# Start-up load order and activation-table preloads, a shorter mLSTM output-gate chain, and gate-matrix batches interleaved with the PEER down-projection tiles

A Trainium2 kernel in raw Bass, reviewed for correctness before it was run.

## The reference

~~~python
import math
import jax, jax.numpy as jnp
from jax import lax
import numpy as np
D_MODEL = 1024
BATCH = 1
SEQ = 512
DEPTH = 1
N_META = 16
CHUNK = 64
PAD = CHUNK - N_META
M_HEADS = 4
R_HEADS = 4
HEAD_DIM = D_MODEL // (M_HEADS + R_HEADS)
M_WIDTH = M_HEADS * HEAD_DIM
R_WIDTH = R_HEADS * HEAD_DIM
MIX_WIDTH = M_WIDTH + R_WIDTH
PROJ_WIDTH = 4 * M_WIDTH + 4 * R_WIDTH + 2 * M_HEADS
PEER_HEADS = 8
PEER_KEYS = 128
PEER_EXPERTS = PEER_KEYS * PEER_KEYS
PEER_TOPK = 16
PEER_QDIM = 256
PEER_TOKEN_BLOCK = 256
ROPE_BASE = 10000.0
EPS = 1e-6
kernel_name = "hymba_mlstm_retnet_peer_block"
F32 = jnp.float32
def rmsnorm(x, w):
    xf = x.astype(F32)
    y = xf * lax.rsqrt(jnp.mean(xf * xf, axis=-1, keepdims=True) + EPS) * w.astype(F32)
    return y.astype(x.dtype)
def head_norm(x, w):
    H, d = x.shape[1], x.shape[3]
    mu = jnp.mean(x, axis=-1, keepdims=True)
    xc = x - mu
    var = jnp.mean(xc * xc, axis=-1, keepdims=True)
    return xc * lax.rsqrt(var + EPS) * w.astype(F32).reshape(1, H, 1, d)
def split_heads(t, n_heads):
    B, L, _ = t.shape
    return t.reshape(B, L, n_heads, -1).transpose(0, 2, 1, 3)
def merge_heads(t):
    B, H, L, d = t.shape
    return t.transpose(0, 2, 1, 3).reshape(B, L, H * d)
def to_chunks(t):
    B, H, L, d = t.shape
    return t.reshape(B, H, L // CHUNK, CHUNK, d)
def rotary(x, pos):
    half = x.shape[-1] // 2
    inv_freq = ROPE_BASE ** (-jnp.arange(half, dtype=F32) / half)
    ang = pos[:, None] * inv_freq[None, :]
    cos, sin = jnp.cos(ang), jnp.sin(ang)
    x1, x2 = x[..., :half], x[..., half:]
    return jnp.concatenate([x1 * cos - x2 * sin, x1 * sin + x2 * cos], axis=-1)
def mlstm_heads(q, k, v, i_pre, f_pre):
    B, H, N, C, dk = k.shape
    dv = v.shape[-1]
    k = k * (dk ** -0.5)
    log_f = jax.nn.log_sigmoid(f_pre)
    log_i = i_pre
    b = jnp.cumsum(log_f, axis=-1)
    g = b[..., -1]
    a = g[..., None] - b + log_i
    def step(carry, inp):
        c_st, n_st, m_st = carry
        k_c, v_c, a_c, g_c = inp
        m_new = jnp.maximum(g_c + m_st, jnp.max(a_c, axis=-1))
        decay = jnp.exp(g_c + m_st - m_new)
        w = jnp.exp(a_c - m_new[..., None])
        kw = k_c * w[..., None]
        c_new = decay[..., None, None] * c_st + jnp.einsum('bhjk,bhjv->bhkv', kw, v_c)
        n_new = decay[..., None] * n_st + jnp.sum(kw, axis=2)
        return (c_new, n_new, m_new), (c_st, n_st, m_st)
    init = (jnp.zeros((B, H, dk, dv), F32), jnp.zeros((B, H, dk), F32), jnp.zeros((B, H), F32))
    xs = (jnp.moveaxis(k, 2, 0), jnp.moveaxis(v, 2, 0), jnp.moveaxis(a, 2, 0), jnp.moveaxis(g, 2, 0))
    _, (c_prev, n_prev, m_prev) = lax.scan(step, init, xs)
    c_prev = jnp.moveaxis(c_prev, 0, 2)
    n_prev = jnp.moveaxis(n_prev, 0, 2)
    m_prev = jnp.moveaxis(m_prev, 0, 2)
    causal = jnp.tril(jnp.ones((C, C), dtype=bool))
    d_log = b[..., :, None] - b[..., None, :] + log_i[..., None, :]
    d_log = jnp.where(causal, d_log, -jnp.inf)
    inter_log = b + m_prev[..., None]
    m_t = jnp.maximum(inter_log, jnp.max(d_log, axis=-1))
    w_inter = jnp.exp(inter_log - m_t)
    s = jnp.einsum('bhncd,bhnjd->bhncj', q, k) * jnp.exp(d_log - m_t[..., None])
    num = (w_inter[..., None] * jnp.einsum('bhncd,bhndv->bhncv', q, c_prev)
           + jnp.einsum('bhncj,bhnjv->bhncv', s, v))
    den = w_inter * jnp.einsum('bhncd,bhnd->bhnc', q, n_prev) + jnp.sum(s, axis=-1)
    return num / jnp.maximum(jnp.abs(den), jnp.exp(-m_t))[..., None]
def retention_heads(q, k, v):
    B, H, N, C, dk = k.shape
    dv = v.shape[-1]
    k = k * (dk ** -0.5)
    log_gamma = jnp.log1p(-jnp.exp2(-5.0 - jnp.arange(H, dtype=F32)))
    idx = jnp.arange(C, dtype=F32)
    rel = idx[:, None] - idx[None, :]
    causal = rel >= 0
    decay_intra = jnp.where(causal, jnp.exp(log_gamma[:, None, None] * jnp.where(causal, rel, 0.0)), 0.0)
    decay_cross = jnp.exp(log_gamma[:, None] * (idx + 1.0))
    decay_state = jnp.exp(log_gamma[:, None] * (C - 1.0 - idx))
    decay_chunk = jnp.exp(log_gamma * C)
    kz = k * decay_state[None, :, None, :, None]
    def step(r_st, inp):
        k_c, v_c = inp
        r_new = decay_chunk[None, :, None, None] * r_st + jnp.einsum('bhjk,bhjv->bhkv', k_c, v_c)
        return r_new, r_st
    _, r_prev = lax.scan(step, jnp.zeros((B, H, dk, dv), F32), (jnp.moveaxis(kz, 2, 0), jnp.moveaxis(v, 2, 0)))
    r_prev = jnp.moveaxis(r_prev, 0, 2)
    s = jnp.einsum('bhncd,bhnjd->bhncj', q, k) * decay_intra[None, :, None]
    inner = jnp.einsum('bhncj,bhnjv->bhncv', s, v)
    cross = decay_cross[None, :, None, :, None] * jnp.einsum('bhncd,bhndv->bhncv', q, r_prev)
    return inner + cross
def mixer_sublayer(h, norm_w, w_in, gate_bias, m_norm_w, r_norm_w, w_out):
    B, L, _ = h.shape
    a = rmsnorm(h, norm_w)
    a = jnp.pad(a, ((0, 0), (PAD, 0), (0, 0)))
    Lp = L + PAD
    n_chunks = Lp // CHUNK
    proj = (a @ w_in).astype(F32)
    sizes = [M_WIDTH] * 4 + [R_WIDTH] * 4
    offsets = [int(o) for o in np.cumsum(sizes)]
    mq, mk, mv, mo, rq, rk, rv, rg, gates = jnp.split(proj, offsets, axis=-1)
    gates = gates + gate_bias.astype(F32)
    gates = gates.transpose(0, 2, 1).reshape(B, 2 * M_HEADS, n_chunks, CHUNK)
    i_pre, f_pre = gates[:, :M_HEADS], gates[:, M_HEADS:]
    h_m = mlstm_heads(to_chunks(split_heads(mq, M_HEADS)), to_chunks(split_heads(mk, M_HEADS)),
                      to_chunks(split_heads(mv, M_HEADS)), i_pre, f_pre)
    h_m = h_m.reshape(B, M_HEADS, Lp, HEAD_DIM)
    out_m = merge_heads(head_norm(jax.nn.sigmoid(split_heads(mo, M_HEADS)) * h_m, m_norm_w))
    pos = jnp.arange(Lp, dtype=F32) - PAD
    rq_h = rotary(split_heads(rq, R_HEADS), pos)
    rk_h = rotary(split_heads(rk, R_HEADS), pos)
    ret = retention_heads(to_chunks(rq_h), to_chunks(rk_h), to_chunks(split_heads(rv, R_HEADS)))
    ret = ret.reshape(B, R_HEADS, Lp, HEAD_DIM)
    out_r = merge_heads(jax.nn.silu(split_heads(rg, R_HEADS)) * head_norm(ret, r_norm_w))
    y = jnp.concatenate([out_m, out_r], axis=-1)[:, PAD:].astype(h.dtype)
    return y @ w_out
def peer_ffn(x, w_query, sub_keys, w_down, w_up):
    B, L, D = x.shape
    T = B * L
    TB = PEER_TOKEN_BLOCK
    n_blk = -(-T // TB)
    t = jnp.pad(x.reshape(T, D), ((0, n_blk * TB - T), (0, 0))).reshape(n_blk, TB, D)
    def block(xb):
        q = (xb @ w_query).astype(F32).reshape(TB, PEER_HEADS, 2, PEER_QDIM // 2)
        s = jnp.einsum('thpd,pnd->thpn', q, sub_keys.astype(F32))
        s1, i1 = lax.top_k(s[:, :, 0], PEER_TOPK)
        s2, i2 = lax.top_k(s[:, :, 1], PEER_TOPK)
        cand = (s1[..., :, None] + s2[..., None, :]).reshape(TB, PEER_HEADS, PEER_TOPK * PEER_TOPK)
        cidx = (i1[..., :, None] * PEER_KEYS + i2[..., None, :]).reshape(TB, PEER_HEADS, PEER_TOPK * PEER_TOPK)
        top, sel = lax.top_k(cand, PEER_TOPK)
        eidx = jnp.take_along_axis(cidx, sel, axis=-1)
        gate = jax.nn.softmax(top, axis=-1)
        u = jnp.take(w_down, eidx, axis=0)
        act = jax.nn.gelu(jnp.einsum('thkd,td->thk', u, xb).astype(F32), approximate=False)
        vv = jnp.take(w_up, eidx, axis=0)
        return jnp.einsum('thk,thkd->td', (gate * act).astype(xb.dtype), vv)
    out = lax.map(block, t).reshape(n_blk * TB, D)[:T]
    return out.reshape(B, L, D)
def setup_inputs(seed: int = 0) -> dict:
    key = jax.random.key(seed)
    ks = jax.random.split(key, 16)
    nrm = jax.random.normal
    x = nrm(ks[0], (BATCH, SEQ, D_MODEL), F32)
    meta_tokens = nrm(ks[1], (N_META, D_MODEL), F32)
    norm1_w = 1.0 + 0.01 * nrm(ks[2], (DEPTH, D_MODEL), F32)
    w_in = nrm(ks[3], (DEPTH, D_MODEL, PROJ_WIDTH), F32) * D_MODEL ** -0.5
    i_bias = 0.1 * nrm(ks[4], (DEPTH, M_HEADS), F32)
    f_bias = jnp.linspace(3.0, 6.0, M_HEADS, dtype=F32)[None, :] + 0.01 * nrm(ks[5], (DEPTH, M_HEADS), F32)
    gate_bias = jnp.concatenate([i_bias, f_bias], axis=-1)
    m_norm_w = 1.0 + 0.01 * nrm(ks[6], (DEPTH, M_WIDTH), F32)
    r_norm_w = 1.0 + 0.01 * nrm(ks[7], (DEPTH, R_WIDTH), F32)
    w_out = nrm(ks[8], (DEPTH, MIX_WIDTH, D_MODEL), F32) * MIX_WIDTH ** -0.5
    norm2_w = 1.0 + 0.01 * nrm(ks[9], (DEPTH, D_MODEL), F32)
    peer_w_query = nrm(ks[10], (DEPTH, D_MODEL, PEER_HEADS * PEER_QDIM), F32) * D_MODEL ** -0.5
    peer_sub_keys = nrm(ks[11], (DEPTH, 2, PEER_KEYS, PEER_QDIM // 2), F32) * (PEER_QDIM // 2) ** -0.5
    peer_w_down = nrm(ks[12], (DEPTH, PEER_EXPERTS, D_MODEL), F32) * D_MODEL ** -0.5
    peer_w_up = nrm(ks[13], (DEPTH, PEER_EXPERTS, D_MODEL), F32) * PEER_HEADS ** -0.5
    final_norm_w = 1.0 + 0.01 * nrm(ks[14], (D_MODEL,), F32)
    return {"x": x, "meta_tokens": meta_tokens, "norm1_w": norm1_w, "w_in": w_in,
            "gate_bias": gate_bias, "m_norm_w": m_norm_w, "r_norm_w": r_norm_w, "w_out": w_out,
            "norm2_w": norm2_w, "peer_w_query": peer_w_query, "peer_sub_keys": peer_sub_keys,
            "peer_w_down": peer_w_down, "peer_w_up": peer_w_up, "final_norm_w": final_norm_w}
def reference(x, meta_tokens, norm1_w, w_in, gate_bias, m_norm_w, r_norm_w, w_out, norm2_w,
              peer_w_query, peer_sub_keys, peer_w_down, peer_w_up, final_norm_w):
    B = x.shape[0]
    meta = jnp.broadcast_to(meta_tokens.astype(x.dtype)[None], (B, N_META, D_MODEL))
    h = jnp.concatenate([meta, x], axis=1)
    for l in range(DEPTH):
        h = h + mixer_sublayer(h, norm1_w[l], w_in[l], gate_bias[l], m_norm_w[l], r_norm_w[l], w_out[l])
        h = h + peer_ffn(rmsnorm(h, norm2_w[l]), peer_w_query[l], peer_sub_keys[l], peer_w_down[l], peer_w_up[l])
    return rmsnorm(h, final_norm_w)[:, N_META:]
_drawn_inputs = setup_inputs
def setup_inputs(seed=0):
    import zlib
    import numpy as np
    out = dict(_drawn_inputs(seed))
    spreads = {}
    factors = {'m_norm_w': 23.843, 'r_norm_w': 41.726, 'norm2_w': 21.29, 'final_norm_w': 33.123}
    for name, (base, spread) in spreads.items():
        noise = np.random.default_rng([zlib.crc32(name.encode()), seed]).standard_normal(out[name].shape)
        drawn = base * np.exp(spread * noise) if base else spread * noise
        out[name] = __import__('jax').numpy.asarray(drawn.astype(out[name].dtype))
    for name, factor in factors.items():
        out[name] = (out[name] * factor).astype(out[name].dtype)
    return out
~~~

## The kernel before

This version passed the check below.

Parts that the change does not touch are left out, as marked.

~~~python
import math
from contextlib import ExitStack
import concourse.bass as bass
from concourse import mybir
F32 = mybir.dt.float32
F32R = mybir.dt.float32r
F16 = mybir.dt.float16
U32 = mybir.dt.uint32
ALU = mybir.AluOpType
ACT = mybir.ActivationFunctionType
AX = mybir.AxisListType
P = 128
D = 1024
KD = D // P
SEQ = 512
META = 16
TOK = SEQ + META
TT = SEQ // P
MH, RH = 4, 4
NH = MH + RH
PH = 8
TOPK = 16
EPS = 1e-6
SCALE = P ** -0.5
GSCALE = 4096.0
B_OUT = 4 * NH
B_QUERY = B_OUT + KD
B_DOWN = B_QUERY + 2 * PH
B_UP = B_DOWN + P
B_END = B_UP + P
RING = 4
LEAD = 2
PRE = 4
PLAIN = 12
BUILD = 8
POST = P - PRE - TT * (PLAIN + BUILD)
BATCH = 4
PER_TILE = P // BATCH // BUILD
COLS = [SEQ - P * j for j in range(TT)]
S_AT = [sum(COLS[:j]) for j in range(TT + 1)]
S_WIDTH = S_AT[TT] + SEQ
T_COS, T_SIN, T_DEC = 0, TOK, 2 * TOK
T_SWAP = T_DEC + RH * TOK
T_ONE = T_SWAP + P
T_MEAN = T_ONE + P
T_SEL = T_MEAN + P
T_END = T_SEL + MH * P
def mixer_peer_kernel(nc, x, meta, w_blocks, w_gates, gate_bias, gains, final_gain, keys, ident_in, table_in, out):
    a_dram = nc.dram_tensor("act_scratch", (P, P, SEQ), F32, kind="Internal").ap()
    g_dram = nc.dram_tensor("gate_scratch", (P, P, SEQ), F32, kind="Internal").ap()
    ctx = ExitStack()
    with ctx:
        def sb(name, shape, dt=F32, scope=ctx):
            return scope.enter_context(nc.sbuf_tensor(name, shape, dt))
        def sem(name):
            return ctx.enter_context(nc.semaphore(name))
# ... lines 57 to 132 left out
            g_in = sb("g_in", [P, RING, SEQ], scope=region)
            ga = sb("ga", [P, 2, SEQ], scope=region)
            fgain = sb("fgain", [P, D], scope=region)
            junk2 = sb("junk2", [P, D], scope=region)
        ps = ctx.enter_context(nc.psum_tensor("ps", [P, 8, 512], F32))
        w_loaded = [sem(f"w_loaded{i}") for i in range(RING)]
        w_hi, w_lo, w_used = sem("w_hi"), sem("w_lo"), sem("w_used")
        x_loaded = [sem(f"x_loaded{i}") for i in range(TT + 1)]
        c_loaded = sem("c_loaded")
        nt_r, nt_xn, nt_tr, nt_f, nt_hi, nt_lo = (sem(n) for n in ("nt_r", "nt_xn", "nt_tr", "nt_f", "nt_hi", "nt_lo"))
        act_own, dve_own = sem("act_own"), sem("dve_own")
        wg_split_h, wg_split = sem("wg_split_h"), sem("wg_split")
        g_mm, g_an, g_ln, g_u, g_ut, g_ready = (sem(n) for n in ("g_mm", "g_an", "g_ln", "g_u", "g_ut", "g_ready"))
        pj_ev, s_done, p_done, pv_done, den_abs = (sem(n) for n in ("pj_ev", "s_done", "p_done", "pv_done", "den_abs"))
        x_ready, mean_done, xc_ready, sq_ready, var_done, rstd_done = (sem(n) for n in ("x_ready", "mean_done", "xc_ready", "sq_ready", "var_done", "rstd_done"))
        y_ready, y_hi, y_lo, o_exp = (sem(n) for n in ("y_ready", "y_hi", "y_lo", "o_exp"))
        vt_done, vt_ev, bc_done, d_done, masked, sw_done, rope_done = (sem(n) for n in ("vt_done", "vt_ev", "bc_done", "d_done", "masked", "sw_done", "rope_done"))
        mix_added = sem("mix_added")
        qx_ready, sc_done, sc_ev, sc_used = (sem(n) for n in ("qx_ready", "sc_done", "sc_ev", "sc_used"))
# ... lines 152 to 163 left out
        def _(sp):
# ... lines 165 to 171 left out
                    return
                if isinstance(q, int):
                    src = w_blocks[b, :, :]
                else:
                    src = w_blocks[bass.ds(b, 1), :, :].rearrange("o p n -> p (o n)")
                sp.wait_ge(w_lo, free)
                sp.dma_start(raw[:, u, :], src).then_inc(w_loaded[u], 16)
            for t in range(TT):
                sp.dma_start(acc[:, t, :], x[0, t * P:(t + 1) * P, :]).then_inc(x_loaded[t], 16)
            sp.dma_start(gain[:, :], gains).then_inc(c_loaded, 16)
            sp.dma_start(ident[:, :], ident_in).then_inc(c_loaded, 16)
            sp.dma_start(mt[:, :], meta).then_inc(x_loaded[TT], 16)
            sp.dma_start(wg[:, :], w_gates).then_inc(c_loaded, 16)
            sp.dma_start(gb[:, :], gate_bias).then_inc(c_loaded, 16)
            for u in range(RING):
                load_weights(0, u)
            sp.dma_start(table[:, :], table_in).then_inc(c_loaded, 16)
            sp.dma_start(keys_t[:, :, :], keys).then_inc(c_loaded, 16)
            with sp.Fori(1, (B_DOWN + PRE) // RING) as q:
                for u in range(RING):
                    load_weights(q, u)
            def store_act(q, u):
                n = known(q * RING + u)
                ready = known(q * RING + (u + 1))
                sp.wait_ge(a_ready, ready)
                if isinstance(q, int):
                    dst = a_dram[n, :, :]
# ... lines 199 to 209 left out
            with sp.Fori(0, TT) as r:
# ... lines 211 to 217 left out
                for part in range(4):
                    js = slice(part * 32, (part + 1) * 32)
                    if part == 0:
                        sp.wait_ge(g_ev, built)
                    sp.dma_start(g_view[:, js, bass.ds(col, P)], gchunk[:, js, :]).then_inc(chunk_free, 16)
            with sp.Fori(0, POST // RING) as i:
# ... lines 224 to 227 left out
            sp.dma_start(fgain[:, :], final_gain).then_inc(f_loaded, 16)
            def load_ag(q, u, first=False):
                n = known(q * RING + u)
                free = known(q * RING + (u - RING + 1))
# ... lines 232 to 255 left out
        def _(pool):
            def split_low(q, u):
                pool.wait_ge(w_hi, q * RING + (u + 1))
                nc.gpsimd.tensor_tensor(w_l[:, u, :], raw[:, u, :], w_h[:, u, :].bitcast(F32), ALU.subtract).then_inc(w_lo, 1)
            for b in range(LEAD):
                split_low(0, b)
# ... lines 262 to 273 left out
            for b in range(B_OUT + LEAD, B_OUT + RING):
                split_low(b // RING, b % RING)
            pool.wait_ge(w_used, B_OUT + 1)
            nc.gpsimd.iota(iota16[:, :], [[1, P]], base=0, channel_multiplier=0,
                           allow_small_or_imprecise_dtypes=True).then_inc(iota_ready, 1)
# ... lines 279 to 285 left out
        def _(act):
            own = [0]
            def link(ins):
                own[0] += 1
                ins.then_inc(act_own, 1)
                act.wait_ge(act_own, own[0])
            def split_high(q, u, first=False):
                act.wait_ge(w_loaded[u], q * 16 + 16)
                if not first:
                    act.wait_ge(w_used, q * RING + (u - RING + 1))
                nc.scalar.copy(w_h[:, u, :], raw[:, u, :]).then_inc(w_hi, 1)
            def high(b):
                split_high(b // RING, b % RING, first=b < RING)
            def inv_rms(src, n, scratch, ready, rows=P):
                link(nc.scalar.activation(scratch, src, ACT.Square, accum_out=sums[0:rows, n:n + 1]))
                link(nc.scalar.activation(sums[0:rows, n:n + 1], sums[0:rows, n:n + 1], ACT.Ln, bias=EPS, scale=1.0 / D))
                nc.scalar.activation(rstd[0:rows, n:n + 1], sums[0:rows, n:n + 1], ACT.Exp, scale=-0.5).then_inc(ready, 1)
            def high_xt(n):
                t = n if n <= TT else n - TT - 1
                cols = slice(t * P, t * P + P) if n != TT else slice(SEQ, TOK)
                width = P if n != TT else META
                act.wait_ge(nt_f, n + 1)
                nc.scalar.copy(xt_h[:, :, cols], ntmp[:, n % 2, :, 0:width]).then_inc(nt_hi, 1)
            for n in range(TT + 1):
                act.wait_ge(x_loaded[n], 16)
                src = acc[:, n, :] if n < TT else mt[:, :]
                rows = P if n < TT else META
                inv_rms(src, n, junk[0:rows, :], nt_r, rows)
                if n == 0:
                    act.wait_ge(c_loaded, 96)
                    nc.scalar.copy(wg_h[:, :], wg[:, :]).then_inc(wg_split_h, 1)
                if n >= 2:
                    high_xt(n - 2)
            high(0)
            high_xt(TT - 1)
            high(1)
            high_xt(TT)
            act.wait_ge(g_an, 1)
            link(nc.scalar.activation(hxc[0:MH, :], hx[0:MH, :], ACT.Exp))
# ... lines 325 to 328 left out
            for h in range(NH + 1):
# ... lines 330 to 333 left out
                if h >= 1:
# ... lines 335 to 340 left out
                    if g < MH:
                        act.wait_ge(bc_done, g + 1)
                        act.wait_ge(g_ready, 1)
                        if g >= 1:
                            act.wait_ge(p_done, g)
                            act.wait_ge(x_ready, g)
                        for j in range(TT):
                            nc.scalar.activation(decay[:, S_AT[j]:S_AT[j + 1]], ps[:, 5, P * j:SEQ], ACT.Exp,
# ... lines 349 to 355 left out
                if h < NH:
                    act.wait_ge(w_used, 4 * h + 1)
                    if is_m:
                        if h >= 2:
                            act.wait_ge(s_done, h - 1)
                        nc.scalar.copy(qT[:, pair, :], ps[:, 0, :]).then_inc(pj_ev, 1)
                    else:
                        if h > MH:
                            act.wait_ge(rope_done, h - MH)
                        nc.scalar.copy(q_raw[:, :], ps[:, 0, :]).then_inc(pj_ev, 1)
                    high(4 * h + 1 + LEAD)
                    act.wait_ge(w_used, 4 * h + 2)
                    dst = kT[:, pair, :] if is_m else k_raw[:, :]
                    nc.scalar.copy(dst[:, 0:SEQ], ps[:, 1, :])
                    nc.scalar.copy(dst[:, SEQ:TOK], ps[:, 2, 0:META]).then_inc(pj_ev, 1)
                if h >= 1:
                    g = h - 1
                    act.wait_ge(pv_done, g + 1)
                    if g < MH:
                        nc.scalar.activation(hden[:, :], ps[:, 3, :], ACT.Abs).then_inc(den_abs, 1)
                    else:
                        nc.scalar.copy(hx[:, :], ps[:, 7, :]).then_inc(x_ready, 1)
# ... lines 378 to 426 left out
            with act.Fori(1, PH // 2) as i2:
                for half in range(2):
                    for p in range(2):
                        split_high(i2 + (B_QUERY // RING + half), (2 * half + p + LEAD) % RING)
                    query(i2 * 2 + half)
            def gelu(q, u, first=False):
                act.wait_ge(w_used, q * RING + (B_DOWN + u + 1))
                if not first:
                    act.wait_ge(a_stored[u % 2], q * 32 + 16 * (u // 2))
                nc.scalar.activation(a_out[:, u % 2, :], ps[:, u % 2, :], ACT.Gelu).then_inc(a_ready, 1)
            def down_tile(q, u, first=False):
                split_high(q + (B_DOWN // RING + (u + LEAD) // RING), (u + LEAD) % RING)
                gelu(q, u, first)
            for u in range(RING):
                down_tile(0, u, first=u < 2)
            with act.Fori(0, TT) as r:
# ... lines 443 to 450 left out
                for i in range(BUILD // RING):
                    for u in range(RING):
                        down_tile(r * ((PLAIN + BUILD) // RING) + (PLAIN + PRE) // RING + i, u)
                        for k in range(PER_TILE):
                            n = (i * RING + u) * PER_TILE + k
                            act.wait_ge(gm_done, r * (P // BATCH) + (n + 1))
                            nc.scalar.activation(gchunk[:, :, n * BATCH:(n + 1) * BATCH].rearrange("p j t -> p t j"),
                                                 ps[:, 2 + n % 2, :].rearrange("p (t j) -> p t j", t=BATCH),
                                                 ACT.Copy, scale=1.0 / GSCALE).then_inc(g_ev, 1)
            with act.Fori(0, POST // RING) as i:
                for u in range(RING):
                    down_tile(i + (P - POST) // RING, u)
            def high_ga(q, u, first=False):
                act.wait_ge(ga_done, q * RING + (u + 1))
                if not first:
                    act.wait_ge(w_used, q * RING + (B_UP + u - RING + 1))
                nc.scalar.copy(y_h[:, u, :], ga[:, u % 2, :]).then_inc(ga_hi, 1)
            for u in range(LEAD):
                high_ga(0, u, first=True)
            def up_tile(q, u):
                split_high(q + (B_UP // RING + (u + LEAD) // RING), (u + LEAD) % RING)
                high_ga(q + (u + LEAD) // RING, (u + LEAD) % RING, first=isinstance(q, int) and q == 0 and u < LEAD)
            for u in range(RING):
                up_tile(0, u)
            with act.Fori(1, P // RING - 1) as q:
                for u in range(RING):
                    up_tile(q, u)
            for u in range(RING - LEAD):
                up_tile(P // RING - 1, u)
            for t in range(TT):
                act.wait_ge(res_added, t + 1)
                inv_rms(acc[:, t, :], 2 * TT + 1 + t, junk2[:, :], f_r)
        @block.vector
        def _(dve):
            own = [0]
            def link(ins):
                own[0] += 1
                ins.then_inc(dve_own, 1)
                dve.wait_ge(dve_own, own[0])
            def scale_rows(n):
# ... lines 491 to 493 left out
                if n >= 2:
                    dve.wait_ge(nt_tr, n - 1)
                nc.vector.tensor_scalar(xn[0:rows, n % 2, :], src, rstd[0:rows, n:n + 1], None, ALU.mult).then_inc(nt_xn, 1)
            def apply_gain(n):
                width = META if n == TT else P
# ... lines 499 to 503 left out
                nc.vector.tensor_tensor(ntmp[:, n % 2, :, 0:width], src[:, :, 0:width],
                                        gain[:, g0:g0 + KD].unsqueeze(2).broadcast_to([P, KD, width]),
                                        ALU.mult).then_inc(nt_f, 1)
            def low_xt(n):
                t = n if n <= TT else n - TT - 1
                cols = slice(t * P, t * P + P) if n != TT else slice(SEQ, TOK)
                width = P if n != TT else META
                dve.wait_ge(nt_hi, n + 1)
                nc.vector.tensor_tensor(xt_l[:, :, cols], ntmp[:, n % 2, :, 0:width], xt_h[:, :, cols].bitcast(F32),
                                        ALU.subtract).then_inc(nt_lo, 1)
            dve.wait_ge(c_loaded, 96)
            for n in range(TT + 1):
                scale_rows(n)
                if n == 0:
                    dve.wait_ge(wg_split_h, 1)
                    nc.vector.tensor_tensor(wg_l[:, :], wg[:, :], wg_h[:, :].bitcast(F32), ALU.subtract).then_inc(wg_split, 1)
                if n >= 1:
                    apply_gain(n - 1)
                if n >= 2:
                    low_xt(n - 2)
            apply_gain(TT)
            low_xt(TT - 1)
            low_xt(TT)
            gi, gf, gl = (probs[0:MH, k * TOK:(k + 1) * TOK] for k in range(3))
            gs, gu, g1 = (decay[0:MH, k * TOK:(k + 1) * TOK] for k in range(3))
            dve.wait_ge(g_mm, 1)
            link(nc.vector.tensor_scalar(gi[:, META:TOK], ps[0:MH, 4, :], gb[:, 0:1], None, ALU.add))
            link(nc.vector.tensor_scalar(gf[:, META:TOK], ps[0:MH, 5, :], gb[:, 1:2], None, ALU.add))
            link(nc.vector.tensor_scalar(gi[:, 0:META], ps[0:MH, 6, 0:META], gb[:, 0:1], None, ALU.add))
            link(nc.vector.tensor_scalar(gf[:, 0:META], ps[0:MH, 7, 0:META], gb[:, 1:2], None, ALU.add))
            nc.vector.scalar_tensor_tensor(hx[0:MH, :], gf[:, META:TOK], -1.0, gf[:, META:TOK], ALU.mult, ALU.min).then_inc(g_an, 1)
            nc.vector.scalar_tensor_tensor(rot[0:MH, 0:META], gf[:, 0:META], -1.0, gf[:, 0:META], ALU.mult, ALU.min).then_inc(g_an, 1)
            link(nc.vector.memset(g1, 1.0))
            dve.wait_ge(g_ln, 1)
# ... lines 538 to 541 left out
            link(nc.vector.tensor_tensor_scan(gm[:, 0, :], g1, gu, 0.0, ALU.mult, ALU.max))
            nc.vector.tensor_tensor(gm[:, 1, :], gm[:, 0, :], gs, ALU.add).then_inc(g_u, 1)
            dve.wait_ge(g_ut, 1)
            nc.vector.tensor_copy(u_col[:, 0:TT, :], ps[:, 4, 0:TT * MH].rearrange("p (t h) -> p t h", h=MH))
            nc.vector.tensor_copy(u_col[0:META, TT, :], ps[0:META, 4, TT * MH:(TT + 1) * MH]).then_inc(g_ready, 1)
            for h in range(NH + 1):
                if h >= 1:
                    g = h - 1
                    gp = g % 2
                    if g >= MH:
                        dve.wait_ge(sw_done, g - MH + 1)
                        if g >= 2:
                            dve.wait_ge(s_done, g - 1)
                        cos, sin = table_cols(T_COS, TOK), table_cols(T_SIN, TOK)
                        link(nc.vector.tensor_tensor(rot[:, 0:SEQ], ps[:, 5, :], sin[:, 0:SEQ], ALU.mult))
                        link(nc.vector.tensor_tensor(qT[:, gp, :], q_raw[:, :], cos[:, 0:SEQ], ALU.mult))
                        link(nc.vector.tensor_tensor(qT[:, gp, :], qT[:, gp, :], rot[:, 0:SEQ], ALU.add))
                        nc.vector.tensor_tensor(rot[:, 0:SEQ], ps[:, 6, :], sin[:, 0:SEQ], ALU.mult)
                        link(nc.vector.tensor_tensor(rot[:, SEQ:TOK], ps[:, 2, 32:32 + META], sin[:, SEQ:TOK], ALU.mult))
                        link(nc.vector.tensor_tensor(kT[:, gp, :], k_raw[:, :], cos, ALU.mult))
                        nc.vector.tensor_tensor(kT[:, gp, :], kT[:, gp, :], rot[:, :], ALU.add).then_inc(rope_done, 1)
                    if g < MH:
                        dve.wait_ge(pj_ev, 4 * g + 4)
                        link(nc.vector.tensor_scalar(og[:, gp, :], og[:, gp, :], 1.0, None, ALU.add))
                        link(nc.vector.reciprocal(og[:, gp, :], og[:, gp, :]))
                    else:
                        dve.wait_ge(o_exp, g - MH + 1)
                        link(nc.vector.tensor_scalar(eg[:, :], eg[:, :], 1.0, None, ALU.add))
                        link(nc.vector.reciprocal(eg[:, :], eg[:, :]))
                        link(nc.vector.tensor_tensor(og[:, gp, :], og[:, gp, :], eg[:, :], ALU.mult))
                    if g >= 1:
                        dve.wait_ge(y_hi, g)
                        nc.vector.tensor_tensor(y_l[:, g - 1, :], hy[:, :], y_h[:, g - 1, :].bitcast(F32), ALU.subtract).then_inc(y_lo, 1)
                    dve.wait_ge(s_done, g + 1)
                    if g < MH:
# ... lines 577 to 583 left out
                        dec = decay[:, S_AT[j]:S_AT[j + 1]] if g < MH else table_cols(T_DEC + (g - MH) * TOK, w)
                        nc.vector.scalar_tensor_tensor(probs[:, S_AT[j]:S_AT[j + 1]], ps[:, bank, at:at + w], SCALE, dec,
                                                       ALU.mult, ALU.mult)
                    dec = decay[0:META, S_AT[TT]:S_WIDTH] if g < MH else table_cols(T_DEC + (g - MH) * TOK + META, SEQ, META)
                    nc.vector.scalar_tensor_tensor(probs[0:META, S_AT[TT]:S_WIDTH], ps[0:META, 5, :], SCALE, dec,
                                                   ALU.mult, ALU.mult).then_inc(p_done, 1)
                    if g < MH:
                        dve.wait_ge(den_abs, g + 1)
                        link(nc.vector.tensor_tensor(hden[:, :], hden[:, :], floor[:, :], ALU.max))
                        link(nc.vector.reciprocal(hden[:, :], hden[:, :]))
                        link(nc.vector.tensor_tensor(hx[:, :], ps[:, 7, :], hden[:, :], ALU.mult))
                        nc.vector.tensor_tensor(hx[:, :], hx[:, :], og[:, gp, :], ALU.mult).then_inc(x_ready, 1)
                    dve.wait_ge(mean_done, g + 1)
                    nc.vector.tensor_tensor(hxc[:, :], hx[:, :], ps[:, 4, :], ALU.subtract).then_inc(xc_ready, 1)
                    dve.wait_ge(rstd_done, g + 1)
                    head_gain = gain[:, 2 * KD + g:2 * KD + g + 1]
                    if g < MH:
                        nc.vector.scalar_tensor_tensor(hy[:, :], hxc[:, :], head_gain, hsq[:, :], ALU.mult, ALU.mult).then_inc(y_ready, 1)
                    else:
                        link(nc.vector.scalar_tensor_tensor(hxc[:, :], hxc[:, :], head_gain, hsq[:, :], ALU.mult, ALU.mult))
                        nc.vector.tensor_tensor(hy[:, :], hxc[:, :], og[:, gp, :], ALU.mult).then_inc(y_ready, 1)
            dve.wait_ge(y_hi, NH)
            nc.vector.tensor_tensor(y_l[:, NH - 1, :], hy[:, :], y_h[:, NH - 1, :].bitcast(F32), ALU.subtract).then_inc(y_lo, 1)
            dve.wait_ge(w_used, B_QUERY)
            for t in range(TT):
                for half in range(2):
# ... lines 610 to 625 left out
            class Steps:
                def __init__(self, index, size):
                    self.index, self.size, self.start, self.n = index, size, own[0], 0
                def step(self, ins):
                    self.n += 1
                    ins.then_inc(dve_own, 1)
                def value(self):
                    return self.index * self.size + (self.start + self.n)
# ... lines 634 to 665 left out
            with dve.Fori(0, TT) as r:
# ... lines 667 to 726 left out
                for n in range(P // BATCH):
                    slot = n % 2
                    if n >= 2:
                        dve.wait_ge(gm_done, r * (P // BATCH) + (n - 1))
                    for c in range(BATCH):
                        t = n * BATCH + c
# ... lines 733 to 735 left out
                        last = nc.vector.tensor_scalar(onehot[:, slot, 2, c, :], iota16[:, :], route_t[:, 1, t:t + 1], gate_l[:, t:t + 1],
                                                       ALU.is_equal, ALU.mult)
                    last.then_inc(oh_ready, 1)
            steps.end(TT)
            def weigh(q, u, first=False):
                dve.wait_ge(ag_loaded[u], q * 32 + 32)
                if not first:
                    dve.wait_ge(ga_lo, q * RING + (u - 1))
                nc.vector.tensor_tensor(ga[:, u % 2, :], a_in[:, u, :], g_in[:, u, :], ALU.mult).then_inc(ga_done, 1)
                dve.wait_ge(ga_hi, q * RING + (u + 1))
                nc.vector.tensor_tensor(y_l[:, u, :], ga[:, u % 2, :], y_h[:, u, :].bitcast(F32), ALU.subtract).then_inc(ga_lo, 1)
            for u in range(RING):
                weigh(0, u, first=u < 2)
            with dve.Fori(1, P // RING) as q:
                for u in range(RING):
                    weigh(q, u)
            dve.wait_ge(w_used, B_END)
            for t in range(TT):
                for half in range(2):
# ... lines 755 to 758 left out
            for t in range(TT):
                n = 2 * TT + 1 + t
                dve.wait_ge(f_r, t + 1)
                nc.vector.scalar_tensor_tensor(acc[:, t, :], acc[:, t, :], rstd[:, n:n + 1], fgain[:, :], ALU.mult, ALU.mult).then_inc(f_done, 1)
        @block.tensor
        def _(pe):
            def three(out_ap, stat, mov, first=True, last=True):
                for i, (s_, m_) in enumerate(((stat[0], mov[0]), (stat[0], mov[1]), (stat[1], mov[0]))):
                    ins = nc.tensor.matmul(out_ap, s_, m_, start=first and i == 0, stop=last and i == 2)
                return ins
            def project(u, bank, width=SEQ, cols=slice(0, SEQ), at=0):
                for k in range(KD):
                    ws = (w_h[:, u, k * P:(k + 1) * P], w_l[:, u, k * P:(k + 1) * P])
                    ins = three(ps[:, bank, at:at + width], ws, (xt_h[:, k, cols], xt_l[:, k, cols]), k == 0, k == KD - 1)
                return ins
            def norm_tile(n):
                rows = META if n == TT else P
                pe.wait_ge(nt_xn, n + 1)
                if n >= 2:
                    pe.wait_ge(nt_f, n - 1)
                for k in range(KD):
                    bank = 2 * (n % 2) + k // 4
                    at = (k % 4) * P
                    ins = nc.tensor.transpose(ps[:, bank, at:at + rows], xn[0:rows, n % 2, k * P:(k + 1) * P], ident[0:rows, 0:rows])
                ins.then_inc(nt_tr, 1)
            pe.wait_ge(c_loaded, 96)
            for n in range(TT + 1):
                norm_tile(n)
            pe.wait_ge(nt_lo, TT + 1)
            pe.wait_ge(wg_split, 1)
            for bank, g0, cols in ((4, 0, slice(0, SEQ)), (5, MH, slice(0, SEQ)), (6, 0, slice(SEQ, TOK)), (7, MH, slice(SEQ, TOK))):
                for k in range(KD):
                    at = k * 2 * MH + g0
                    ins = three(ps[0:MH, bank, 0:cols.stop - cols.start], (wg_h[:, at:at + MH], wg_l[:, at:at + MH]),
                                (xt_h[:, k, cols], xt_l[:, k, cols]), k == 0, k == KD - 1)
            ins.then_inc(g_mm, 1)
            for h in range(NH + 1):
                is_m = h < MH
                g, gp = h - 1, (h - 1) % 2
                hp = h % 2
                def block_of(s):
                    b = 4 * h + s
                    pe.wait_ge(w_lo, b + 1)
                    if b >= 2:
                        pe.wait_ge(pj_ev, b - 1)
                    return b
                if h < NH:
                    b = block_of(0)
                    project(b % RING, 0).then_inc(w_used, 1)
                if h == 0:
                    pe.wait_ge(g_u, 1)
                    for j in range(TT):
                        nc.tensor.transpose(ps[:, 4, j * MH:(j + 1) * MH], decay[0:MH, TOK + META + j * P:TOK + META + (j + 1) * P], ident[0:MH, 0:MH])
                    nc.tensor.transpose(ps[0:META, 4, TT * MH:(TT + 1) * MH], decay[0:MH, TOK:TOK + META], ident[0:MH, 0:MH]).then_inc(g_ut, 1)
                if h >= 1:
                    pe.wait_ge(vt_ev, g + 1)
# ... lines 815 to 820 left out
                    for j, (bank, at) in enumerate(((3, 0), (4, 0), (6, 0), (4, COLS[1]))):
                        nc.tensor.matmul(ps[:, bank, at:at + COLS[j]], kT[:, gp, j * P:(j + 1) * P], qT[:, gp, j * P:SEQ], start=True, stop=True)
                    nc.tensor.matmul(ps[0:META, 5, :], kT[:, gp, SEQ:TOK], qT[:, gp, :], start=True, stop=True).then_inc(s_done, 1)
                if h < NH:
                    b = block_of(1)
                    project(b % RING, 1)
                    if h > MH:
                        pe.wait_ge(rope_done, h - MH)
                    project(b % RING, 2, META, slice(SEQ, TOK), 0).then_inc(w_used, 1)
                if h >= 1:
                    pe.wait_ge(p_done, g + 1)
# ... lines 832 to 837 left out
                    if g < MH:
                        over_keys(3, table_cols(T_ONE, P, META), [table_cols(T_ONE, P)] * TT)
                    over_keys(7, v_meta[:, gp, :], [v_tok[:, gp, j * P:(j + 1) * P] for j in range(TT)]).then_inc(pv_done, 1)
                if h < NH:
                    b = block_of(2)
                    project(b % RING, 0)
                    pe.wait_ge(pj_ev, 4 * h + 2)
                    project(b % RING, 2, META, slice(SEQ, TOK), META).then_inc(w_used, 1)
                if h >= 1:
                    pe.wait_ge(x_ready, g + 1)
                    nc.tensor.matmul(ps[:, 4, :], table_cols(T_MEAN, P), hx[:, :], start=True, stop=True).then_inc(mean_done, 1)
                if h < NH:
                    b = block_of(3)
                    project(b % RING, 1).then_inc(w_used, 1)
                if h >= 1:
                    pe.wait_ge(sq_ready, g + 1)
                    nc.tensor.matmul(ps[:, 3, :], table_cols(T_MEAN, P), hsq[:, :], start=True, stop=True).then_inc(var_done, 1)
                if h < NH:
                    if is_m:
                        if h == 0:
                            pe.wait_ge(g_u, 1)
                        for bank, row in ((5, 0), (6, 1)):
                            ins = nc.tensor.matmul(ps[:, bank, :], table[0:MH, T_SEL + h * P:T_SEL + (h + 1) * P], gm[:, row, META:TOK],
                                                   start=True, stop=True)
                        ins.then_inc(bc_done, 1)
                    else:
                        pe.wait_ge(pj_ev, 4 * h + 3)
                        swap = table_cols(T_SWAP, P)
                        nc.tensor.matmul(ps[:, 5, :], swap, q_raw[:, :], start=True, stop=True)
                        nc.tensor.matmul(ps[:, 6, :], swap, k_raw[:, 0:SEQ], start=True, stop=True)
                        nc.tensor.matmul(ps[:, 2, 32:32 + META], swap, k_raw[:, SEQ:TOK], start=True, stop=True).then_inc(sw_done, 1)
                    pe.wait_ge(pj_ev, 4 * h + 3)
                    if h == 0:
                        pe.wait_ge(g_ready, 1)
                    for j in range(TT):
                        nc.tensor.transpose(ps[:, 7, j * P:(j + 1) * P], vT[:, j * P:(j + 1) * P], ident[:, :])
                    nc.tensor.transpose(ps[0:META, 4, 0:P], vT[:, SEQ:TOK], ident[:, :]).then_inc(vt_done, 1)
            def add_rows(u, slot, first, last):
                for t in range(TT):
# ... lines 877 to 883 left out
            for j in range(KD):
                pe.wait_ge(w_lo, B_OUT + j + 1)
                add_rows(j % RING, j, j == 0, j == KD - 1).then_inc(w_used, 1)
            pe.wait_ge(mix_added, TT)
            for n in range(TT + 1, 2 * TT + 1):
                norm_tile(n)
            pe.wait_ge(nt_lo, 2 * TT + 1)
            def query(i, u0, first=False):
                for p in range(2):
                    pe.wait_ge(w_lo, i * 2 + (B_QUERY + p + 1))
                    if not first:
                        pe.wait_ge(qx_ready, i * 2 + (p - 1))
                    project(u0 + p, p).then_inc(w_used, 1)
                for p in range(2):
                    pe.wait_ge(qx_ready, i * 2 + (p + 1))
                    if not first:
                        pe.wait_ge(sc_ev, i * 2 + (p - 1))
                    for t in range(TT):
                        ins = nc.tensor.matmul(ps[:, 2 + p, t * P:(t + 1) * P], qx[:, p, t * P:(t + 1) * P], keys_t[:, p, :],
                                               start=True, stop=True)
                    ins.then_inc(sc_done, 1)
            query(0, 0, first=True)
            query(1, 2)
            with pe.Fori(1, PH // 2) as i2:
                for half in range(2):
                    query(i2 * 2 + half, 2 * half)
            def down_tile(q, u, first=False):
                pe.wait_ge(w_lo, q * RING + (B_DOWN + u + 1))
                if not first:
                    pe.wait_ge(a_ready, q * RING + (u - 1))
                project(u, u % 2).then_inc(w_used, 1)
            for u in range(RING):
                down_tile(0, u, first=u < 2)
            with pe.Fori(0, TT) as r:
                with pe.Fori(0, PLAIN // RING) as i:
                    for u in range(RING):
                        down_tile(r * ((PLAIN + BUILD) // RING) + i + PRE // RING, u)
                pe.wait_ge(route_ready, r + 1)
                for i in range(3):
                    ins = nc.tensor.transpose(ps[:, 4, i * P:(i + 1) * P], route[:, i, :], ident[:, :])
                ins.then_inc(route_tr, 1)
                for i in range(BUILD // RING):
                    for u in range(RING):
                        down_tile(r * ((PLAIN + BUILD) // RING) + (PLAIN + PRE) // RING + i, u)
                        for k in range(PER_TILE):
                            n = (i * RING + u) * PER_TILE + k
                            pe.wait_ge(oh_ready, r * (P // BATCH) + (n + 1))
                            if n >= 2:
                                pe.wait_ge(g_ev, r * (P // BATCH) + (n - 1))
                            for c in range(BATCH):
                                for part in (1, 2):
                                    ins = nc.tensor.matmul(ps[:, 2 + n % 2, c * P:(c + 1) * P], onehot[:, n % 2, 0, c, :],
                                                           onehot[:, n % 2, part, c, :], start=part == 1, stop=part == 2)
                            ins.then_inc(gm_done, 1)
            with pe.Fori(0, POST // RING) as i:
                for u in range(RING):
                    down_tile(i + (P - POST) // RING, u)
            pe.wait_ge(a_ready, P)
            pe.wait_ge(g_ev, TT * P // BATCH)
            def up_tile(q, u, first=False, last=False):
                pe.wait_ge(w_lo, q * RING + (B_UP + u + 1))
                pe.wait_ge(ga_lo, q * RING + (u + 1))
                add_rows(u, u, first, last).then_inc(w_used, 1)
            for u in range(RING):
                up_tile(0, u, first=u == 0)
# ... lines 949 to 974 left out
def kernel(x, meta_tokens, norm1_w, w_in, gate_bias, m_norm_w, r_norm_w, w_out, norm2_w,
# ... lines 976 to 1005 left out
    for name in arrays:
        arrays[name] = np.ascontiguousarray(arrays[name])
        args[name] = nc.dram_tensor("in_" + name, arrays[name].shape, F32, kind="ExternalInput").ap()
    out = nc.dram_tensor("out_dram", (1, SEQ, D), F32, kind="ExternalOutput").ap()
# ... lines 1010 to 1014 left out
~~~

## The change

The change shortens several serial stretches of the block. Start-up no longer waits for the large table and key loads: they get their own semaphore `t_loaded`, while the gains and identity move ahead in the DMA order and the ScalarE table set is loaded early. In the mLSTM heads the sigmoid denominator is folded into the normaliser, so one reciprocal replaces two. In the PEER phase the build of the gate matrix is spread over 16 tiles instead of 8, and its small matmul batches are issued in the middle of a down-projection tile, so that TensorE has work while one-hots are made and PSUM is emptied.

~~~diff
--- before.py
+++ after.py
@@ -30,10 +30,10 @@
 B_END = B_UP + P
 RING = 4
 LEAD = 2
 PRE = 4
-PLAIN = 12
-BUILD = 8
+PLAIN = 8
+BUILD = 16
 POST = P - PRE - TT * (PLAIN + BUILD)
 BATCH = 4
 PER_TILE = P // BATCH // BUILD
 COLS = [SEQ - P * j for j in range(TT)]
@@ -138,8 +138,9 @@
         w_loaded = [sem(f"w_loaded{i}") for i in range(RING)]
         w_hi, w_lo, w_used = sem("w_hi"), sem("w_lo"), sem("w_used")
         x_loaded = [sem(f"x_loaded{i}") for i in range(TT + 1)]
         c_loaded = sem("c_loaded")
+        t_loaded = sem("t_loaded")
         nt_r, nt_xn, nt_tr, nt_f, nt_hi, nt_lo = (sem(n) for n in ("nt_r", "nt_xn", "nt_tr", "nt_f", "nt_hi", "nt_lo"))
         act_own, dve_own = sem("act_own"), sem("dve_own")
         wg_split_h, wg_split = sem("wg_split_h"), sem("wg_split")
         g_mm, g_an, g_ln, g_u, g_ut, g_ready = (sem(n) for n in ("g_mm", "g_an", "g_ln", "g_u", "g_ut", "g_ready"))
@@ -177,17 +178,18 @@
                 sp.wait_ge(w_lo, free)
                 sp.dma_start(raw[:, u, :], src).then_inc(w_loaded[u], 16)
             for t in range(TT):
                 sp.dma_start(acc[:, t, :], x[0, t * P:(t + 1) * P, :]).then_inc(x_loaded[t], 16)
-            sp.dma_start(gain[:, :], gains).then_inc(c_loaded, 16)
-            sp.dma_start(ident[:, :], ident_in).then_inc(c_loaded, 16)
+                if t == 0:
+                    sp.dma_start(gain[:, :], gains).then_inc(c_loaded, 16)
+                    sp.dma_start(ident[:, :], ident_in).then_inc(c_loaded, 16)
             sp.dma_start(mt[:, :], meta).then_inc(x_loaded[TT], 16)
             sp.dma_start(wg[:, :], w_gates).then_inc(c_loaded, 16)
             sp.dma_start(gb[:, :], gate_bias).then_inc(c_loaded, 16)
             for u in range(RING):
                 load_weights(0, u)
-            sp.dma_start(table[:, :], table_in).then_inc(c_loaded, 16)
-            sp.dma_start(keys_t[:, :, :], keys).then_inc(c_loaded, 16)
+            sp.dma_start(table[:, :], table_in).then_inc(t_loaded, 16)
+            sp.dma_start(keys_t[:, :, :], keys).then_inc(t_loaded, 16)
             with sp.Fori(1, (B_DOWN + PRE) // RING) as q:
                 for u in range(RING):
                     load_weights(q, u)
             def store_act(q, u):
@@ -305,15 +307,16 @@
                 cols = slice(t * P, t * P + P) if n != TT else slice(SEQ, TOK)
                 width = P if n != TT else META
                 act.wait_ge(nt_f, n + 1)
                 nc.scalar.copy(xt_h[:, :, cols], ntmp[:, n % 2, :, 0:width]).then_inc(nt_hi, 1)
+            nc.scalar.preload_act_table_set("natural_log_exp_and_others")
             for n in range(TT + 1):
                 act.wait_ge(x_loaded[n], 16)
                 src = acc[:, n, :] if n < TT else mt[:, :]
                 rows = P if n < TT else META
                 inv_rms(src, n, junk[0:rows, :], nt_r, rows)
-                if n == 0:
-                    act.wait_ge(c_loaded, 96)
+                if n == TT:
+                    act.wait_ge(c_loaded, 64)
                     nc.scalar.copy(wg_h[:, :], wg[:, :]).then_inc(wg_split_h, 1)
                 if n >= 2:
                     high_xt(n - 2)
             high(0)
@@ -476,8 +479,9 @@
                 for u in range(RING):
                     up_tile(q, u)
             for u in range(RING - LEAD):
                 up_tile(P // RING - 1, u)
+            nc.scalar.preload_act_table_set("natural_log_exp_and_others")
             for t in range(TT):
                 act.wait_ge(res_added, t + 1)
                 inv_rms(acc[:, t, :], 2 * TT + 1 + t, junk2[:, :], f_r)
         @block.vector
@@ -510,12 +514,12 @@
                 width = P if n != TT else META
                 dve.wait_ge(nt_hi, n + 1)
                 nc.vector.tensor_tensor(xt_l[:, :, cols], ntmp[:, n % 2, :, 0:width], xt_h[:, :, cols].bitcast(F32),
                                         ALU.subtract).then_inc(nt_lo, 1)
-            dve.wait_ge(c_loaded, 96)
+            dve.wait_ge(c_loaded, 64)
             for n in range(TT + 1):
                 scale_rows(n)
-                if n == 0:
+                if n == TT:
                     dve.wait_ge(wg_split_h, 1)
                     nc.vector.tensor_tensor(wg_l[:, :], wg[:, :], wg_h[:, :].bitcast(F32), ALU.subtract).then_inc(wg_split, 1)
                 if n >= 1:
                     apply_gain(n - 1)
@@ -523,8 +527,9 @@
                     low_xt(n - 2)
             apply_gain(TT)
             low_xt(TT - 1)
             low_xt(TT)
+            dve.wait_ge(t_loaded, 32)
             gi, gf, gl = (probs[0:MH, k * TOK:(k + 1) * TOK] for k in range(3))
             gs, gu, g1 = (decay[0:MH, k * TOK:(k + 1) * TOK] for k in range(3))
             dve.wait_ge(g_mm, 1)
             link(nc.vector.tensor_scalar(gi[:, META:TOK], ps[0:MH, 4, :], gb[:, 0:1], None, ALU.add))
@@ -559,13 +564,9 @@
                         nc.vector.tensor_tensor(rot[:, 0:SEQ], ps[:, 6, :], sin[:, 0:SEQ], ALU.mult)
                         link(nc.vector.tensor_tensor(rot[:, SEQ:TOK], ps[:, 2, 32:32 + META], sin[:, SEQ:TOK], ALU.mult))
                         link(nc.vector.tensor_tensor(kT[:, gp, :], k_raw[:, :], cos, ALU.mult))
                         nc.vector.tensor_tensor(kT[:, gp, :], kT[:, gp, :], rot[:, :], ALU.add).then_inc(rope_done, 1)
-                    if g < MH:
-                        dve.wait_ge(pj_ev, 4 * g + 4)
-                        link(nc.vector.tensor_scalar(og[:, gp, :], og[:, gp, :], 1.0, None, ALU.add))
-                        link(nc.vector.reciprocal(og[:, gp, :], og[:, gp, :]))
-                    else:
+                    if g >= MH:
                         dve.wait_ge(o_exp, g - MH + 1)
                         link(nc.vector.tensor_scalar(eg[:, :], eg[:, :], 1.0, None, ALU.add))
                         link(nc.vector.reciprocal(eg[:, :], eg[:, :]))
                         link(nc.vector.tensor_tensor(og[:, gp, :], og[:, gp, :], eg[:, :], ALU.mult))
@@ -589,11 +590,12 @@
                                                    ALU.mult, ALU.mult).then_inc(p_done, 1)
                     if g < MH:
                         dve.wait_ge(den_abs, g + 1)
                         link(nc.vector.tensor_tensor(hden[:, :], hden[:, :], floor[:, :], ALU.max))
+                        dve.wait_ge(pj_ev, 4 * g + 4)
+                        link(nc.vector.scalar_tensor_tensor(hden[:, :], og[:, gp, :], 1.0, hden[:, :], ALU.add, ALU.mult))
                         link(nc.vector.reciprocal(hden[:, :], hden[:, :]))
-                        link(nc.vector.tensor_tensor(hx[:, :], ps[:, 7, :], hden[:, :], ALU.mult))
-                        nc.vector.tensor_tensor(hx[:, :], hx[:, :], og[:, gp, :], ALU.mult).then_inc(x_ready, 1)
+                        nc.vector.tensor_tensor(hx[:, :], ps[:, 7, :], hden[:, :], ALU.mult).then_inc(x_ready, 1)
                     dve.wait_ge(mean_done, g + 1)
                     nc.vector.tensor_tensor(hxc[:, :], hx[:, :], ps[:, 4, :], ALU.subtract).then_inc(xc_ready, 1)
                     dve.wait_ge(rstd_done, g + 1)
                     head_gain = gain[:, 2 * KD + g:2 * KD + g + 1]
@@ -780,11 +782,12 @@
                     bank = 2 * (n % 2) + k // 4
                     at = (k % 4) * P
                     ins = nc.tensor.transpose(ps[:, bank, at:at + rows], xn[0:rows, n % 2, k * P:(k + 1) * P], ident[0:rows, 0:rows])
                 ins.then_inc(nt_tr, 1)
-            pe.wait_ge(c_loaded, 96)
+            pe.wait_ge(c_loaded, 64)
             for n in range(TT + 1):
                 norm_tile(n)
+            pe.wait_ge(t_loaded, 32)
             pe.wait_ge(nt_lo, TT + 1)
             pe.wait_ge(wg_split, 1)
             for bank, g0, cols in ((4, 0, slice(0, SEQ)), (5, MH, slice(0, SEQ)), (6, 0, slice(SEQ, TOK)), (7, MH, slice(SEQ, TOK))):
                 for k in range(KD):
@@ -906,13 +909,18 @@
             query(1, 2)
             with pe.Fori(1, PH // 2) as i2:
                 for half in range(2):
                     query(i2 * 2 + half, 2 * half)
-            def down_tile(q, u, first=False):
+            def down_tile(q, u, first=False, between={}):
                 pe.wait_ge(w_lo, q * RING + (B_DOWN + u + 1))
                 if not first:
                     pe.wait_ge(a_ready, q * RING + (u - 1))
-                project(u, u % 2).then_inc(w_used, 1)
+                for k in range(KD):
+                    ws = (w_h[:, u, k * P:(k + 1) * P], w_l[:, u, k * P:(k + 1) * P])
+                    ins = three(ps[:, u % 2, :], ws, (xt_h[:, k, 0:SEQ], xt_l[:, k, 0:SEQ]), k == 0, k == KD - 1)
+                    if k in between:
+                        between[k]()
+                ins.then_inc(w_used, 1)
             for u in range(RING):
                 down_tile(0, u, first=u < 2)
             with pe.Fori(0, TT) as r:
                 with pe.Fori(0, PLAIN // RING) as i:
@@ -921,21 +929,23 @@
                 pe.wait_ge(route_ready, r + 1)
                 for i in range(3):
                     ins = nc.tensor.transpose(ps[:, 4, i * P:(i + 1) * P], route[:, i, :], ident[:, :])
                 ins.then_inc(route_tr, 1)
+                def gate_batch(n):
+                    pe.wait_ge(oh_ready, r * (P // BATCH) + (n + 1))
+                    if n >= 2:
+                        pe.wait_ge(g_ev, r * (P // BATCH) + (n - 1))
+                    for c in range(BATCH):
+                        for part in (1, 2):
+                            ins = nc.tensor.matmul(ps[:, 2 + n % 2, c * P:(c + 1) * P], onehot[:, n % 2, 0, c, :],
+                                                   onehot[:, n % 2, part, c, :], start=part == 1, stop=part == 2)
+                    ins.then_inc(gm_done, 1)
                 for i in range(BUILD // RING):
                     for u in range(RING):
-                        down_tile(r * ((PLAIN + BUILD) // RING) + (PLAIN + PRE) // RING + i, u)
-                        for k in range(PER_TILE):
-                            n = (i * RING + u) * PER_TILE + k
-                            pe.wait_ge(oh_ready, r * (P // BATCH) + (n + 1))
-                            if n >= 2:
-                                pe.wait_ge(g_ev, r * (P // BATCH) + (n - 1))
-                            for c in range(BATCH):
-                                for part in (1, 2):
-                                    ins = nc.tensor.matmul(ps[:, 2 + n % 2, c * P:(c + 1) * P], onehot[:, n % 2, 0, c, :],
-                                                           onehot[:, n % 2, part, c, :], start=part == 1, stop=part == 2)
-                            ins.then_inc(gm_done, 1)
+                        n0 = (i * RING + u) * PER_TILE
+                        step = KD // PER_TILE
+                        between = {step * (k + 1) - 2: (lambda n=n0 + k: gate_batch(n)) for k in range(PER_TILE)}
+                        down_tile(r * ((PLAIN + BUILD) // RING) + (PLAIN + PRE) // RING + i, u, between=between)
             with pe.Fori(0, POST // RING) as i:
                 for u in range(RING):
                     down_tile(i + (P - POST) // RING, u)
             pe.wait_ge(a_ready, P)
~~~

## The check

The check is the build for the chip, then a run in the instruction-level simulator with its race detector on. The run must end, and the outputs must be finite and agree with the reference within bounds. The ways it can end:

A. it passes
B. a data race: two accesses to the same memory (SBUF, PSUM or DRAM) that nothing orders, a PSUM bank conflict among them
C. a semaphore race: a wait that different increments can meet, or an increment or clear that is not ordered with a wait and can change what the wait sees
D. deadlock or hang: instructions wait on each other for ever, whether the build finds the cycle, the simulator stops, or the run times out
E. NaN or inf turns up in an output or on the way
F. wrong values: finite, but they differ from the reference by more than the check allows
G. a read of memory that was never written or still holds another tile's data, or an access out of bounds
H. the build refuses the kernel: no space, an operand or instruction that the hardware rules do not allow, or a check of the builder such as low-precision accumulation
I. the chip stops the program with an error

## The review, before the run

**Gate batches inside a down tile (least trusted).** `PER_TILE` is 128/4/16 = 2 and `step` is 4, so `between` has keys 2 and 6. Each tile issues batches n0 and n0+1, and 16 tiles issue all 32.

The danger is a cycle. ACT empties a batch only after `gelu`, which waits for this tile's `w_used`, and that increment now comes after both batches.
- Batch n0 waits for `g_ev` to reach `r*32 + n0-1`, so batch n0-2 must be emptied. Batch n0+1 needs batch n0-1.
- With two batches per tile, both belong to the previous tile, whose `w_used` has already fired. There is no cycle. With the former four per tile, n0+2 would have needed n0 from the same tile, and that would hang.
- `oh_ready` for n needs `gm_done` n-1, that is, batch n-2 finished on PE. This also holds.

**PSUM in that phase.** The open group sits in bank `u % 2`, and the batches use banks 2 and 3. The Trainium skill's PSUM page limits a start flag's clearing to its own bank, so the half-finished projection keeps its bits. `ins` in `gate_batch` is local, so `w_used` rides on the k=7 matmul. Batches 0 and 1 of a later r have no `g_ev` wait. The eight plain tiles before them wait on `a_ready`, which ACT raises after emptying batches 30 and 31.

**Loop counts.** POST = 128-4-96 = 28, or seven rings. The down index uses r*6, plain tiles start at ring 1, build tiles at ring 3 and POST at ring 25. These cover 0..31 once. ACT's visible build loop uses the same names. The hidden SP loop bodies are taken to do so as well.

**Load semaphores.** `c_loaded` now has four DMAs (gain, ident, wg, gb), 64 in total, and all three visible waits say 64. `t_loaded` has two, 32 in total. Every wait asks for the full sum. PE waits for `t_loaded` before its first use of `table` or `keys_t`, and DVE waits before the gate work. ACT does not wait directly, but it passes `g_an`, which DVE raises after its own wait.

**Moved wg split.** At n=4 ACT runs `inv_rms(4)`, copies `wg_h`, then calls `high_xt(2)`. DVE at n=4 runs `scale_rows(4)`, then waits for `wg_split_h`. ACT reaches n=4 after `high_xt(1)`, which needs `nt_f` 2, raised in DVE's n=2 trip. `high_xt(2)` needs `nt_f` 3 from DVE's n=3 trip. PE reads the split only after `wg_split`. There is no cycle.

**mLSTM chain.** `og` holds exp(-o). The old result was ps7/hden · 1/(1+og), and the new one is ps7/((1+og)·hden), which is equal up to rounding. The `scalar_tensor_tensor` operand order matches its other uses. Each rewrite of `hden` is linked.
- `pj_ev` 4g+4 is raised by ACT in iteration g, before `den_abs` g+1, so the later wait cannot block.
- Bank 7 and `hden` are last read by the instruction that raises `x_ready`. PE waits for it before overwriting bank 7, and ACT before rewriting `hden`.
- `og` is last read earlier than before, so the protection of its slot can only be stronger.
- `own[0]` counts the removed links itself, and `Steps` starts from it.

**Range.** exp(-o) stays modest for unit-scale projections, and `floor` still bounds the denominator. No new overflow appears.

**Table preload.** `preload_act_table_set("natural_log_exp_and_others")` is the one new builder call. The set name matches the skill's ScalarE page, which says that set holds both exp and ln. Loads for activations outside the active set are placed by the compiler, so a preload should not change values. The residual risk is that the builder rejects the call.

**Hidden lines.** A leftover wait of 96 on `c_loaded` in unseen code would hang. The three consumers seen before the change are all updated.

Chances: A 0.82, B 0.03, C 0.01, D 0.04, E 0.01, F 0.02, G 0.01, H 0.05, I 0.01.

Forecast: A

## The result

The version passed the check.

## Which parts matter

Each of these was run through the same check:

- the change without its part at lines 181 to 309 (from `sp.dma_start(gain[:, :], gains).then_inc(c_loaded, 16)`) of the kernel before: failed with a semaphore race ("SemaphoreRace: DVE (I-2238) waits for semaphore $112 c_loaded >= 64, which can be met by SP (I-56) (incremented it to 16), SP (I-57) (incremented it to 32), SP (I-59) (incremented it to 48), SP (I-60) (incremented it to 64) and also by SP (I-59) (incremented it to 48), SP (I-60) (incremented it to 64), SP (I-65) (incremented it to 80), SP (I-66) (incremented it to 96): on hardware the wait may pass after either.")
- the change without its part at lines 593 to 787 (from `link(nc.vector.reciprocal(hden[:, :], hden[:, :]))`) of the kernel before: deadlocked ("DeadlockException: Deadlock detected! / simulate(): machine quiescent with 30 timeline(s) still parked — deadlock: /   core 0 I-2244: parked on SemWait { wait: SyncWait { sync_type: semaphore, id: 116, ant_name: Some("nt_tr"), wait_mode: sem_ge_imm, wait_value: Some(1), wait_reg: None }, receive_overhead_ns: 7 }")
- the change without its part at lines 910 to 937 (from `def down_tile(q, u, first=False):`) of the kernel before: passed the check

## Why

The full change passes. The runs with a part left out settle the semaphore split; the rest is argued from the code.

**Load semaphores.** SP now puts four DMAs on `c_loaded` (gain, ident, wg, gb: 4·16 = 64) and two on `t_loaded` (table, keys: 32). ACT, DVE and PE wait for `c_loaded` 64; DVE and PE wait for `t_loaded` 32. Each wait asks for the whole sum, so only one set of increments can meet it.

Leaving out the SP side (and the first preload with it) put all six DMAs back on `c_loaded`. The detector then reported that DVE's 64 "can be met by" two different sets of four. That is a semaphore race, because DMAs may complete in any order. Reordering the DMAs while lowering the waits to 64 would therefore not have been enough.

**Every consumer changed together.** Leaving out lines 593 to 787 put PE's `pe.wait_ge(c_loaded, 96)` back while SP raises `c_loaded` only to 64. In code order that wait stands before PE's first `norm_tile(n)`, whose last transpose raises `nt_tr`. PE therefore never raises it, and the report shows an instruction parked on `nt_tr` with wait value 1. The message does not name its engine. Printed code that waits for that value is `dve.wait_ge(nt_tr, n - 1)` at n = 2; `apply_gain`, which runs earlier, has lines left out. This run also dropped PE's `t_loaded` wait and the second half of the mLSTM rewrite (the fold into `hden`), while the earlier removal of the `og` add and reciprocal stayed. It stopped before the heads, so it says nothing about the latter.

**Gate batches inside a down tile.** PER_TILE is 128/4/16 = 2, `step` is 4 and the keys are 2 and 6, both below KD = 8, so each batch is issued once.
- ACT empties a tile's batches only after `gelu`, which waits for `w_used`, and `w_used` now follows both batches. Besides their one-hots, batches n0 and n0+1 wait for n0-2 and n0-1 to be emptied, which belong to the previous tile.
- With BUILD = 8 and the same interleaving there would be four batches. On PE, batch n0+2 would wait for ACT to empty n0, while ACT stood earlier, at the `gelu` of the same tile, waiting for `w_used` (not run).
- `lambda n=n0 + k:` binds the batch number at once. Without the default, both calls would issue n0+1 (not run).
- The projection group stays open in bank `u % 2` while batches use banks 2 and 3, so a batch's `start` clears no bits of the open group.

The version without this interleaving also passed, with two batches after each of 16 tiles. The placement is therefore not needed for correctness.

**Tile counts.** POST is 128 - 4 - 4·24 = 28, or 7 rings. Round r covers rings 6r+1 to 6r+6, and the tail covers 25 to 31.

**mLSTM heads.** x/d · 1/(1+e) equals x/((1+e)·d) up to rounding. `link` orders each rewrite of `hden`. The wait `dve.wait_ge(pj_ev, 4 * g + 4)` still stands before the read of `og`. Omitting it would leave that read without its direct wait (not run).

**Moved wg split.** ACT and DVE both moved it to n = TT, and PE waits for `wg_split` after the norm tiles.

**Not settled.** No run isolates the mLSTM rewrite, either table preload, the new tile counts, the moved wg split or either `t_loaded` wait. Nothing shown measures a gain in time.

## On a chip

The pass does not show that the preloads leave the right activation tables in place on a chip: the Trainium skill's ScalarE page ("ScalarE: Activation LUTs") says a function missing from the active set gives smooth wrong values without a fault, and that a compiler pass normally places the loads. Whether the simulator models table state, and how much time the change saves, rests on nothing shown.

## The review in hindsight

The forecast was right. The step that decided it was counting instead of trusting: "Every wait asks for the full sum", with 64 and 32 worked out from the DMAs. The run that put all six DMAs back on `c_loaded` failed at exactly that point.

The remark that a leftover wait of 96 "would hang" was borne out by the run that restored PE's 96. The review had checked the three printed waits and placed the remaining risk in unseen code.

It gave the least trust to the gate batches inside the down tile and ruled the cycle out with PER_TILE = 2, noting that four per tile would hang. That argument agrees with the pass, though the four-batch case was not run. The version without the interleaving passed too, so the semaphore split was the place where leaving a part out actually broke the kernel.

The `preload_act_table_set` call drew the largest share of doubt, 0.05 for a refused build. The build accepted it. That doubt was fair, since no printed code used the call before the change.

## What to carry to other kernels

When DMAs are split between two semaphores, recount each one: as long as its DMAs may complete in any order, every wait should ask for the sum of all increments issued on it so far, including every one that can still be in flight. A smaller number can be met by a different set of DMAs. Change every waiting engine in the same edit, because one old threshold that is now too high stops that engine before it raises the semaphores that others need. When work is moved ahead of an increment, check that nothing in the moved work waits, directly or through other engines, for a step that comes after that increment.
